# A change to a kernel

A Trainium2 kernel in Tile for eight cores. Each change is traced through the code before it is run; then its result is given, and at the end why.

## The inputs

From the reference program:

~~~python
D_MODEL = 2048
BATCH = 1
SEQ = 512
DEPTH = 1
GRID_W = 64
ROPE_THETA = 10000.0
Q_BLOCK = 128
EPS = 1e-6
HEAD_DIM = 128
HA = 8
HKV = 2
G_A = HA // HKV
HB = 8
QK_NOPE = 128
QK_ROPE = 64
V_DIM = 128
KV_RANK = 512
QK_B = QK_NOPE + QK_ROPE
W_QA = HA * HEAD_DIM
W_KA = HKV * HEAD_DIM
W_VA = HKV * HEAD_DIM
W_QB = HB * QK_B
W_CKV = KV_RANK
W_KPE = QK_ROPE
W_IN = W_QA + W_KA + W_VA + W_QB + W_CKV + W_KPE
MIX_A = HA * HEAD_DIM
MIX_B = HB * V_DIM
MIX_W = MIX_A + MIX_B
D_FF = 4 * D_MODEL
N_MOD = 6
kernel_name = "hybrid_gqa_mla_axialrope_block"
_drawn_inputs = setup_float32
def setup_float32(seed: int = 0) -> dict:
    key = jax.random.key(0)
    ks = jax.random.split(key, 20)
    f = jnp.float32
    def w(k, shape, fan_in):
        return jax.random.normal(k, shape, f) * (fan_in ** -0.5)
    def gain(k, shape):
        return 1.0 + 0.05 * jax.random.normal(k, shape, f)
    L = DEPTH
    return {
        "x": jax.random.normal(ks[0], (BATCH, SEQ, D_MODEL), f),
        "c": jax.random.normal(ks[1], (BATCH, D_MODEL), f),
        "w_ada": w(ks[2], (L, D_MODEL, N_MOD * D_MODEL), D_MODEL),
        "b_ada": 0.02 * jax.random.normal(ks[3], (L, N_MOD * D_MODEL), f),
        "g_pre_attn": gain(ks[4], (L, D_MODEL)),
        "w_in": w(ks[5], (L, D_MODEL, W_IN), D_MODEL),
        "g_q_a": gain(ks[6], (L, HEAD_DIM)),
        "g_k_a": gain(ks[7], (L, HEAD_DIM)),
        "g_ckv": gain(ks[8], (L, KV_RANK)),
        "w_kv_b": w(ks[9], (L, KV_RANK, HB * (QK_NOPE + V_DIM)), KV_RANK),
        "g_out_a": gain(ks[10], (L, MIX_A)),
        "g_out_b": gain(ks[11], (L, MIX_B)),
        "w_out": w(ks[12], (L, MIX_W, D_MODEL), MIX_W),
        "g_post_attn": gain(ks[13], (L, D_MODEL)),
        "g_pre_mlp": gain(ks[14], (L, D_MODEL)),
        "w_mlp_in": w(ks[15], (L, D_MODEL, D_FF), D_MODEL),
        "w_mlp_out": w(ks[16], (L, D_FF, D_MODEL), D_FF),
        "g_post_mlp": gain(ks[17], (L, D_MODEL)),
    }
def setup_float32(seed=0):
    import zlib
    import numpy as np
    out = dict(_drawn_inputs(seed))
    spreads = {}
    factors = {'g_pre_attn': 7.518,
     'g_q_a': 8.0,
     'g_k_a': 8.0,
     'g_ckv': 3.505,
     'g_out_a': 3.224,
     'g_out_b': 3.352}
    for name, (base, spread) in spreads.items():
        noise = np.random.default_rng([zlib.crc32(name.encode()), seed]).standard_normal(out[name].shape)
        drawn = base * np.exp(spread * noise) if base else spread * noise
        out[name] = __import__('jax').numpy.asarray(drawn.astype(out[name].dtype))
    for name, factor in factors.items():
        out[name] = (out[name] * factor).astype(out[name].dtype)
    return out
def setup_inputs():
    return {k: jnp.asarray(v).astype(jnp.bfloat16) for k, v in setup_float32(0).items()}
~~~

## The kernel

This version passes the check below. Lines that stand in the diff are not repeated here, as marked.

~~~python
import numpy as np
import ml_dtypes
import concourse.bass as bass
from concourse import mybir
BF = mybir.dt.bfloat16
F32 = mybir.dt.float32
ALU = mybir.AluOpType
ACT = mybir.ActivationFunctionType
AX = mybir.AxisListType
RG = [list(range(8))]
ALL = ("core_a", "core_b", "hbm")
EPS = 1e-6
def input_shard_spec():
    return {
        "w_kv_b": (None, None, ALL),
        "w_mlp_in": (None, None, ALL),
        "w_mlp_out": (None, ALL, None),
    }
def _rope_np(dim):
    t = np.arange(512)
    row, col = (t // 64).astype(np.float32), (t % 64).astype(np.float32)
    half = dim // 2
    inv = np.float32(10000.0) ** (-np.arange(0, half, 2, dtype=np.float32) / np.float32(half))
    ar, ac = row[:, None] * inv, col[:, None] * inv
    ang = np.concatenate([ar, ar, ac, ac], axis=-1).astype(np.float32)
    def lay(a):
        return a.reshape(4, 128, dim).transpose(1, 0, 2).reshape(128, 4 * dim)
    return lay(np.cos(ang)).astype(np.float32), lay(np.sin(ang)).astype(np.float32)
def kernel(tc, ins, outs):
    nc = tc.nc
    V, S, G, T = nc.vector, nc.scalar, nc.gpsimd, nc.tensor
    out = outs[0]
    def gate(later, *earlier, sync=True):
        kind = mybir.DependencyClass.Sync if sync else mybir.DependencyClass.NoSync
        for e in earlier:
            tc.add_manual_dep(later.ins, e.ins.name, mybir.DependencyInfo(kind, mybir.DependencyReason.DATA), reason="pace")
    p = np.arange(128)
    ident = np.eye(128, dtype=np.float32)
    selY = np.zeros((128, 2, 32), np.float32)
    for t in range(2):
        for i in range(16):
            selY[np.arange(8) * 16 + i, t, t * 16 + i] = 1
    selB = np.zeros((128, 2, 128), np.float32)
    for r in range(2):
        for m in range(128):
            selB[2 * (m // 32) + r, r, m] = 1
    selX = np.zeros((8, 128, 2, 32), np.float32)
    for k in range(8):
        for t in range(2):
            for i in range(16):
                selX[k, 16 * k + i, t, 16 * t + i] = 1
    cb = np.concatenate([ident, selY.reshape(128, -1), selB.reshape(128, -1)], 1).astype(ml_dtypes.bfloat16)
    hh = (p[:, None] % 32 == p[None, :] % 32).astype(np.float32)
    cosA, sinA = _rope_np(128)
    cosB, sinB = _rope_np(64)
    cf = np.concatenate([np.full((128, 1), 1 / 16, np.float32), hh], 1).astype(np.float32)
    ctab = np.concatenate([cosA, sinA, cosB, sinB], 1).astype(np.float32)
    d_cb = nc.inline_tensor(cb, name="c_bf")
    d_cf = nc.inline_tensor(cf, name="c_f32")
    d_tab = nc.inline_tensor(ctab, name="c_tab")
    d_sx = nc.inline_tensor(selX.reshape(1024, 64).astype(ml_dtypes.bfloat16), name="c_selx")
    pid = nc.sync.partition_id()
    pidg = nc.gpsimd.partition_id()
    import contextlib
    es = contextlib.ExitStack()
    with es:
        sb = es.enter_context(tc.sbuf_pool(name="sb", bufs=1))
        ovp = es.enter_context(tc.sbuf_pool(name="ov", bufs=1))
        psp = es.enter_context(tc.psum_pool(name="ps", bufs=1))
        K = 1024
        def ov(shape, dt, name, kb):
            return ovp.tile(shape, dt, name=name, tag=name, offset=int(kb * K))
        def st(shape, dt=BF, name=None, tag=None, bufs=1):
            return sb.tile(shape, dt, name=name, tag=tag or name, bufs=bufs)
        def ps(name, shape, dt=F32, tag="acc"):
            return psp.tile(shape, dt, name=name, tag=tag, bufs={"acc": 4, "tp": 2, "sm": 2}[tag])
        def xchg(pairs, stream, **kw):
            with tc.collective(replica_groups=RG, shared_outs=[o[:] for o, _ in pairs], sems=len(pairs), stream=stream) as cc:
                incs = [cc.remote_dma_broadcast_einops(o[:], i, remote_sem=s, **kw) for (o, i), s in zip(pairs, cc.sems)]
                trig = list(cc.triggers)
                for (o, _), s, n in zip(pairs, cc.sems, incs):
# ... lines 82 to 87 stand in the diff
        consb = st([128, 448], BF, "consb")
        consf = st([128, 129], F32, "consf")
        wa = ins["w_ada"][0].rearrange("(p j) n -> p j n", j=16)
        ada1 = [ov([128, 4, 512], BF, f"ada1_{k}", 64 + 4 * k) for k in range(4)]
        bsl = st([128, 6], BF, "bsl")
        ba = ins["b_ada"][0]
        for k in range(4):
            DS(out=ada1[k][:, :, 0:256], in_=wa[:, 4 * k:4 * k + 4, bass.ds(pid * 256, 256)])
            DS(out=ada1[k][:, :, 256:512], in_=wa[:, 4 * k:4 * k + 4, bass.ds(pid * 256 + 2048, 256)])
            if k == 0:
                DS(out=consf[:, 0:1], in_=d_cf[:, 0:1])
                DS(out=bsl[:, 0:2], in_=ba[bass.ds(pid * 256, 256)].rearrange("(j p) -> p j", p=128))
                DS(out=bsl[:, 2:4], in_=ba[bass.ds(pid * 256 + 2048, 256)].rearrange("(j p) -> p j", p=128))
                DS(out=bsl[:, 4:6], in_=ins["g_pre_attn"][0, bass.ds(pid * 256, 256)].rearrange("(j p) -> p j", p=128))
                DS(out=consb[:, 0:128], in_=d_cb[:, 0:128])
        x = ov([128, 4, 2048], BF, "x", 0)
        xin = ins["x"][0].rearrange("(t p) d -> p t d", p=128)
        xl = [DS(out=x[:, t, :], in_=xin[:, t, :]) for t in range(4)]
        eps = st([128, 1], F32, "eps")
        V.memset(eps[:], EPS)
        ones = st([128, 128], BF, "ones")
        V.memset(ones[:], 1.0)
        identb = consb[:, 0:128]
        selYb = consb[:, 128:192].rearrange("p (t m) -> p t m", t=2)
        selBb = consb[0:8, 192:448].rearrange("p (r m) -> p r m", r=2)
        hhf = consf[:, 1:129]
        s16 = consf[:, 0:1]
        def rstd(o, ss, n, w):
            tmp = st([128, w], F32, "rstdtmp%d" % w, bufs=2)
            S.activation(tmp[:], ss, ACT.Ln, bias=eps[:, 0:1], scale=1.0 / n)
            S.activation(o, tmp[:], ACT.Exp, scale=-0.5)
        ca = st([128, 16], F32, "ca")
        ce = st([128, 16], F32, "ce")
        V.tensor_scalar(ce[:], ct[:], -1.0, 80.0, ALU.mult, ALU.min)
        S.activation(ce[:], ce[:], ACT.Exp)
        V.tensor_scalar(ce[:], ce[:], 1.0, None, ALU.add)
        V.reciprocal(ce[:], ce[:])
        V.tensor_tensor(ca[:], ce[:], ct[:], ALU.mult)
        chi = st([128, 16], BF, "chi")
        clo = st([128, 16], BF, "clo")
        V.tensor_copy(chi[:], ca[:])
        V.tensor_tensor(clo[:], ca[:], chi[:], ALU.subtract)
        crep = st([128, 16, 32], BF, "crep")
        V.tensor_copy(crep[:, :, 0:16], chi[:].unsqueeze(2).broadcast_to([128, 16, 16]))
        V.tensor_copy(crep[:, :, 16:32], clo[:].unsqueeze(2).broadcast_to([128, 16, 16]))
        def matvec(tiles, name):
            acc = ps("mv_" + name, [128, 512], tag="sm")
            for k in range(4):
# ... lines 136 to 145 stand in the diff
        modp = st([128, 4], F32, "modp")
        V.tensor_tensor(modp[:], mps[:], bsl[:, 0:4], ALU.add)
# ... lines 148 to 153 stand in the diff
        W = ov([128, 16, 520], BF, "W", 96)
        wi = ins["w_in"][0].rearrange("(c p) n -> p c n", p=128)
        for k in range(2):
            cs = slice(8 * k, 8 * k + 8)
            for d in (DS(out=W[:, cs, 0:64], in_=wi[:, cs, bass.ds(pid * 64 + 1024, 64)]),
# ... lines 159 to 205 stand in the diff
            T.matmul(bps[:], lhsT=shrep[c], rhs=W[:, c, 0:136], start=(c == 0), stop=(c == 15))
            for t in range(4):
                T.matmul(psS[t][:], lhsT=xT[:, c, 128 * t:128 * t + 128], rhs=W[:, c, 0:136], start=(c == 0), stop=(c == 15))
        bias = st([128, 456], F32, "bias")
        S.copy(bias[:, 0:136], bps[:])
# ... lines 211 to 229 stand in the diff
            if first is not None:
                gate(d, first)
            if len(big) >= 3:
                gate(d, big[-3])
            big.append(d)
# ... lines 235 to 240 stand in the diff
            for k in range(4):
                for mm in range(2):
                    off = 2048 * (2 + 2 * gcp + mm)
                    bulk(out=tiles[k][:, :, 256 * mm:256 * mm + 256], in_=wa[:, 4 * k:4 * k + 4, bass.ds(pid * 256 + off, 256)])
            ada2.append(tiles)
        brow = ov([1, 4, 256], BF, "brow", 155)
        grow = ov([1, 3, 256], BF, "grow", 157)
        for k, m in enumerate((2, 3, 4, 5)):
            gate(DS(out=brow[:, k, :], in_=ba[bass.ds(pid * 256 + 2048 * m, 256)].unsqueeze(0)), big[-4])
        for k, nm in enumerate(("g_post_attn", "g_pre_mlp", "g_post_mlp")):
            gate(DS(out=grow[:, k, :], in_=ins[nm][0, bass.ds(pid * 256, 256)].unsqueeze(0)), big[-4])
        gate(DS(out=consb[:, 128:448], in_=d_cb[:, 128:448]), big[-4])
# ... lines 253 to 261 stand in the diff
            bulk(out=W1[c // 4][:, 2 * (c % 4):2 * (c % 4) + 2, :], in_=w1in[:, 2 * c:2 * c + 2, :])
        W2 = [ov([128, 4, 2048], BF, f"W2_{k}", 16 * k) for k in range(2)]
        w2in = ins["w_mlp_out"][0].rearrange("(c p) n -> p c n", p=128)
# ... lines 265 to 279 stand in the diff
            E.tensor_tensor(a[:], src, ctab_, ALU.mult)
            E.tensor_tensor(b[:], src, stab_, ALU.mult)
            f = D // 4
            av = a[:].rearrange("p t (h w f) -> p (t h) w f", w=2, f=f)
            bv = b[:].rearrange("p t (h w f) -> p (t h) w f", w=2, f=f)
# ... lines 285 to 295 stand in the diff
        kpf = st([128, 4, 64], F32, "kpf")
# ... lines 297 to 302 stand in the diff
            S.activation(junk[:, 0:128], kaf[:, t, :], ACT.Square, accum_out=ssk[:, t:t + 1])
        rstd(rk[:], ssk[:], 128, 4)
        for t in range(4):
# ... lines 306 to 464 stand in the diff
            hs = st([128, 4, 128], BF, "h2s", bufs=2)
# ... lines 466 to 500 stand in the diff
            of = ov([128, 512], F32, f"of{hf}", 104 + 2 * hf)
            V.scalar_tensor_tensor(of[:], yps[:], ry[:, 0:1], grows[:, 3, :], ALU.mult, ALU.mult)
            ob = ov([128, 512], BF, f"ob{hf}", 108 + hf)
            V.tensor_tensor(ob[:], of[:], x1s[hf][:], ALU.add)
            og = ov([128, 8, 512], BF, f"og{hf}", (112.5, 134.5)[hf])
            xchg([(og, ob[:])], "o", repeat="R p f -> S p R f")
            for q in range(4):
                for tt in range(2):
                    r0 = 256 * hf + 128 * tt
# ... lines 510 to 524 stand in the diff
~~~

## The check

Each version is built for the chip and then run in the instruction-level simulator with its race detector on. The run must end, and the outputs must be finite and agree with the reference within bounds. A version can fail by a data race, a semaphore race, a deadlock, NaN or inf, wrong values, a read of memory that it has not written, or a refusal by the build. The simulator fills memory that was never written with NaN and refuses most reads of bytes that still belong to an earlier tile. Tile gives a tile its slot at its first write; tiles of one tag take their slots in the order in which the code first writes them, while other ready work may be reordered; a deadlock over slots is found when the kernel is built. The race detector takes semaphore waits and drains, with what follows from them, as order. Queue order serves between TensorE's matmuls and transposes, except in the row-tile case below; on another engine it does not order a compute instruction's write after an earlier compute instruction's read, whatever the distance. It also counts as data races, when nothing orders them, two engines on one PSUM bank and 32-partition quadrant, reads included; two matmuls from different row tiles of one tiling mode into one bank and quadrant; and two Pool instructions in which different Q7 cores both read or both write the same 16 partitions, the cores being counted from each operand's start partition. A wait on an engine's compute instruction covers its earlier compute instructions. Most reads of SBUF or PSUM bytes last written under another tensor's name are refused, padding included.

## Change 1, to the kernel above

~~~diff
--- before.py
+++ after.py
@@ -82,6 +82,8 @@
                     cc.wait_inc(s, n, acquire=[o[:]])
             return trig
         nc.scalar.preload_act_table_set("natural_log_exp_and_others")
+        ET = mybir.EngineType
+        es.enter_context(tc.manual_schedule(engines={ET.PE, ET.Activation, ET.DVE, ET.Pool}))
         DS = nc.sync.dma_start
         ct = st([128, 16], BF, "ct")
         DS(out=ct[:], in_=ins["c"][0, :].rearrange("(p j) -> p j", j=16))
@@ -136,10 +138,34 @@
                 for q in range(4):
                     T.matmul(acc[32 * q:32 * q + 32, :], lhsT=crep[:, 4 * k + q, :], rhs=tiles[k][:, q, :],
                              start=(k == 0), stop=(k == 3))
-            rows = st([128, 512], F32, "mvrows")
+            rows = ov([128, 512], F32, "mvrows" + name, 36 if name == "a" else 29)
             V.tensor_copy(rows[:], acc[:])
             return rows
+        n_ev = [0]
+        def evac(o, i, scale=None, e=None):
+            n_ev[0] += 1
+            if e == "S" or (e is None and n_ev[0] % 2):
+                if scale is None:
+                    return S.copy(o, i)
+                return S.activation(o, i, ACT.Copy, scale=scale)
+            if scale is None:
+                return V.tensor_copy(o, i)
+            return V.tensor_scalar(o, i, scale, None, ALU.mult)
+        xT = ov([128, 16, 512], BF, "xT", 16)
+        ssx = st([128, 4], F32, "ssx")
+        rx = st([128, 4], F32, "rx")
+        junkx = ov([128, 2048], BF, "junkx", 32)
+        junk = st([128, 512], BF, "junk")
+        def xsq(t):
+            S.activation(junkx[:], x[:, t, :], ACT.Square, accum_out=ssx[:, t:t + 1])
+        def xtr(t, gs, e):
+            for g in gs:
+                tp = ps("xtp", [128, 4, 128], BF, tag="tp")
+                for c in range(4):
+                    T.transpose(tp[:, c, :], x[:, t, (4 * g + c) * 128:(4 * g + c + 1) * 128], identb)
+                evac(xT[:, 4 * g:4 * g + 4, 128 * t:128 * t + 128], tp[:], e=e[g % len(e)])
         rows = matvec(ada1, "a")
+        xsq(0)
         mps = ps("mps", [128, 4], tag="sm")
         for k in range(4):
             T.matmul(mps[:, k:k + 1], lhsT=rows[:, 128 * k:128 * k + 128], rhs=s16, start=True, stop=True)
@@ -148,6 +174,14 @@
         modw = V.scalar_tensor_tensor(modp[:, 2:4], modp[:, 2:4], 1.0, bsl[:, 4:6], ALU.add, ALU.mult)
         modall = st([128, 8, 4], F32, "modall")
         xchg([(modall, modp[:])], None, repeat="R p f -> S p R f")
+        xtr(0, range(4), "V")
+        xsq(1)
+        xtr(1, range(4), "V")
+        xtr(2, range(4), "SV")
+        xtr(3, range(4), "SV")
+        xsq(2)
+        xsq(3)
+        rstd(rx[:], ssx[:], 2048, 4)
         shbf = st([128, 16], BF, "shbf")
         V.tensor_copy(shbf[:].rearrange("p (r j) -> p r j", j=2), modall[:, :, 0:2])
         shrep = [shbf[:, c:c + 1].broadcast_to([128, 128]) for c in range(16)]
@@ -159,47 +193,24 @@
                       DS(out=W[:, cs, 64:128], in_=wi[:, cs, bass.ds(pid * 64 + 3072, 64)]),
                       DS(out=W[:, cs, 128:136], in_=wi[:, cs, bass.ds(pid * 8 + 3584, 8)])):
                 gate(d, modw)
+        DS(out=W[:, :, 136:264], in_=wi[:, :, bass.ds(pid * 128, 128)])
+        gqk = st([128, 2, 128], BF, "gqk")
+        DS(out=gqk[:, 0, :], in_=ins["g_q_a"][0, :].partition_broadcast(128))
+        DS(out=gqk[:, 1, :], in_=ins["g_k_a"][0, :].partition_broadcast(128))
+        tab = ov([128, 1536], F32, "tab", 112.5)
+        DS(out=tab[:], in_=d_tab[:, :])
         DS(out=W[:, :, 264:520], in_=wi[:, :, bass.ds(pid * 192 + 1536, 256)])
-        lastw = DS(out=W[:, :, 136:264], in_=wi[:, :, bass.ds(pid * 128, 128)])
         gcol = st([128, 2], BF, "gcol")
         DS(out=gcol[:, 0:1], in_=ins["g_out_a"][0, bass.ds(pid * 128, 128)].unsqueeze(1))
         DS(out=gcol[:, 1:2], in_=ins["g_out_b"][0, bass.ds(pid * 128, 128)].unsqueeze(1))
         gckv = st([128, 4], BF, "gckv")
         DS(out=gckv[:], in_=ins["g_ckv"][0].rearrange("(j p) -> p j", p=128))
-        gqk = st([128, 2, 128], BF, "gqk")
-        DS(out=gqk[:, 0, :], in_=ins["g_q_a"][0, :].partition_broadcast(128))
-        DS(out=gqk[:, 1, :], in_=ins["g_k_a"][0, :].partition_broadcast(128))
         gcolf = st([128, 2], F32, "gcolf")
+        gckvf = st([128, 4], F32, "gckvf")
+        for c in range(16):
+            (V if c % 4 != 3 else G).tensor_scalar(xT[:, c, :], xT[:, c, :], modall[:, c // 2, 2 + c % 2:3 + c % 2], None, ALU.mult)
         G.tensor_copy(gcolf[:], gcol[:])
-        gckvf = st([128, 4], F32, "gckvf")
         G.tensor_copy(gckvf[:], gckv[:])
-        tab = ov([128, 1536], F32, "tab", 112.5)
-        ltab = DS(out=tab[:], in_=d_tab[:, :])
-        xT = ov([128, 16, 512], BF, "xT", 16)
-        ssx = st([128, 4], F32, "ssx")
-        rx = st([128, 4], F32, "rx")
-        junkx = ov([128, 2048], BF, "junkx", 32)
-        junk = st([128, 512], BF, "junk")
-        n_ev = [0]
-        def evac(o, i, scale=None):
-            n_ev[0] += 1
-            if n_ev[0] % 2:
-                if scale is None:
-                    return S.copy(o, i)
-                return S.activation(o, i, ACT.Copy, scale=scale)
-            if scale is None:
-                return V.tensor_copy(o, i)
-            return V.tensor_scalar(o, i, scale, None, ALU.mult)
-        for t in range(4):
-            S.activation(junkx[:], x[:, t, :], ACT.Square, accum_out=ssx[:, t:t + 1])
-            for g in range(4):
-                tp = ps("xtp", [128, 4, 128], BF, tag="tp")
-                for c in range(4):
-                    T.transpose(tp[:, c, :], x[:, t, (4 * g + c) * 128:(4 * g + c + 1) * 128], identb)
-                V.tensor_copy(xT[:, 4 * g:4 * g + 4, 128 * t:128 * t + 128], tp[:])
-        rstd(rx[:], ssx[:], 2048, 4)
-        for c in range(16):
-            V.tensor_scalar(xT[:, c, :], xT[:, c, :], modall[:, c // 2, 2 + c % 2:3 + c % 2], None, ALU.mult)
         psS = [ps(f"psS{t}", [128, 136]) for t in range(4)]
         bps = ps("bps", [128, 136], tag="sm")
         for c in range(16):
@@ -211,19 +222,28 @@
         kvs = st([128, 4, 136], BF, "kvs")
         for t in range(4):
             kvw = V.scalar_tensor_tensor(kvs[:, t, :], psS[t][:], rx[:, t:t + 1], bias[:, 0:136], ALU.mult, ALU.add)
+        t_cA = tab[:, 0:512].rearrange("p (t d) -> p t d", t=4)
+        t_sA = tab[:, 512:1024].rearrange("p (t d) -> p t d", t=4)
+        t_cB = tab[:, 1024:1280].rearrange("p (t d) -> p t d", t=4)
+        t_sB = tab[:, 1280:1536].rearrange("p (t d) -> p t d", t=4)
+        gtab = [ov([128, 4, 128], F32, f"gtab{k}", 118.5 + 2 * k) for k in range(4)]
         kvg = ov([128, 8, 4, 136], BF, "kvg", 134.5)
         xchg([(kvg, kvs[:])], None, repeat="R p t f -> S p R t f")
-        bpq = ps("bpq", [128, 320], tag="sm")
-        for c in range(16):
-            T.matmul(bpq[:], lhsT=shrep[c], rhs=W[:, c, 136:456], start=(c == 0), stop=(c == 15))
-        S.copy(bias[:, 136:456], bpq[:])
-        psQ = [ps(f"psQ{t}", [128, 320]) for t in range(4)]
-        for c in range(16):
-            for t in range(4):
-                T.matmul(psQ[t][:], lhsT=xT[:, c, 128 * t:128 * t + 128], rhs=W[:, c, 136:456], start=(c == 0), stop=(c == 15))
-        qf = ov([128, 4, 320], F32, "qf", 144)
-        for t in range(4):
-            V.scalar_tensor_tensor(qf[:, t, :], psQ[t][:], rx[:, t:t + 1], bias[:, 136:456], ALU.mult, ALU.add)
+        for k in range(2):
+            gb = gqk[:, k, :].unsqueeze(1).broadcast_to([128, 4, 128])
+            G.tensor_tensor(gtab[2 * k][:], t_cA, gb, ALU.mult)
+            G.tensor_tensor(gtab[2 * k + 1][:], t_sA, gb, ALU.mult)
+        def proj(c0, c1, nm):
+            bp = ps("b" + nm, [128, c1 - c0], tag="sm")
+            for c in range(16):
+                T.matmul(bp[:], lhsT=shrep[c], rhs=W[:, c, c0:c1], start=(c == 0), stop=(c == 15))
+            S.copy(bias[:, c0:c1], bp[:])
+            def run(t):
+                acc = ps("p" + nm, [128, c1 - c0])
+                for c in range(16):
+                    T.matmul(acc[:], lhsT=xT[:, c, 128 * t:128 * t + 128], rhs=W[:, c, c0:c1], start=(c == 0), stop=(c == 15))
+                return acc
+            return run
         big = []
         def bulk(first=None, **kw):
             d = DS(**kw)
@@ -235,6 +255,9 @@
             return d
         wkv = st([128, 4, 256], BF, "wkv")
         bulk(first=kvw, out=wkv[:], in_=ins["w_kv_b"][0].rearrange("(c p) n -> p c n", p=128))
+        wo = ov([128, 2, 2048], BF, "wo", 126.5)
+        for h in range(2):
+            bulk(out=wo[:, h, :], in_=ins["w_out"][0, bass.ds(pid * 128 + 1024 * h, 128), :])
         ada2 = []
         for gcp in range(2):
             tiles = [ov([128, 4, 512], BF, f"ada2_{gcp}_{k}", 64 + 16 * gcp + 4 * k) for k in range(4)]
@@ -253,9 +276,6 @@
         gate(DS(out=consf[:, 1:129], in_=d_cf[:, 1:129]), big[-4])
         selX_ = st([128, 2, 32], BF, "selX")
         gate(DS(out=selX_[:].rearrange("p a b -> p (a b)"), in_=d_sx[bass.ds(pid * 128, 128), :]), big[-4])
-        wo = ov([128, 2, 2048], BF, "wo", 126.5)
-        for h in range(2):
-            bulk(out=wo[:, h, :], in_=ins["w_out"][0, bass.ds(pid * 128 + 1024 * h, 128), :])
         W1 = [ov([128, 8, 1024], BF, "W1a", 32), ov([128, 8, 1024], BF, "W1b", 48)]
         w1in = ins["w_mlp_in"][0].rearrange("(c p) n -> p c n", p=128)
         for c in range(8):
@@ -265,15 +285,6 @@
         for k in range(2):
             for m in range(4):
                 bulk(out=W2[k][:, m, :], in_=w2in[:, 4 * k + m, :])
-        t_cA = tab[:, 0:512].rearrange("p (t d) -> p t d", t=4)
-        t_sA = tab[:, 512:1024].rearrange("p (t d) -> p t d", t=4)
-        t_cB = tab[:, 1024:1280].rearrange("p (t d) -> p t d", t=4)
-        t_sB = tab[:, 1280:1536].rearrange("p (t d) -> p t d", t=4)
-        gtab = [ov([128, 4, 128], F32, f"gtab{k}", 118.5 + 2 * k) for k in range(4)]
-        for k in (1, 0):
-            gb = gqk[:, k, :].unsqueeze(1).broadcast_to([128, 4, 128])
-            G.tensor_tensor(gtab[2 * k][:], t_cA, gb, ALU.mult)
-            G.tensor_tensor(gtab[2 * k + 1][:], t_sA, gb, ALU.mult)
         def rope(o, src, ctab_, stab_, D, E, nm):
             a = st([128, 4, D], F32, "ropeA%d" % D, bufs=1)
             b = st([128, 4, D], F32, "ropeB%d" % D, bufs=1)
@@ -285,11 +296,27 @@
             oview = o.rearrange("p t (h w f) -> p (t h) w f", w=2, f=f)
             E.tensor_tensor(oview[:, :, 0, :], av[:, :, 0, :], bv[:, :, 1, :], ALU.subtract)
             E.tensor_tensor(oview[:, :, 1, :], av[:, :, 1, :], bv[:, :, 0, :], ALU.add)
-        def tpose4(dst, src, D):
+        def tpose4(dst, src, D, e):
             tp = ps("tp4", [128, 512], BF, tag="tp")
             for t in range(4):
                 T.transpose(tp[0:D, 128 * t:128 * t + 128], src(t), identb)
-            evac(dst, tp[0:D, :])
+            evac(dst, tp[0:D, :], e=e)
+        qaf = ov([128, 4, 128], F32, "qaf", 144)
+        qproj = proj(136, 264, "qa")
+        for t in range(4):
+            acc = qproj(t)
+            V.scalar_tensor_tensor(qaf[:, t, :], acc[:], rx[:, t:t + 1], bias[:, 136:264], ALU.mult, ALU.add)
+        ssq = st([128, 4], F32, "ssq")
+        rq = st([128, 4], F32, "rq")
+        for t in range(4):
+            S.activation(junk[:, 0:128], qaf[:, t, :], ACT.Square, accum_out=ssq[:, t:t + 1])
+        rstd(rq[:], ssq[:], 128, 4)
+        scA = st([128, 4], F32, "scA")
+        nscA = st([128, 4], F32, "nscA")
+        S.activation(scA[:], rq[:], ACT.Copy, scale=128 ** -0.5)
+        S.activation(nscA[:], rq[:], ACT.Copy, scale=-(128 ** -0.5))
+        qar = st([128, 4, 128], BF, "qar")
+        rope(qar[:], qaf[:], gtab[0][:], gtab[1][:], 128, V, "qa")
         grp = (pidg // 4) * 2
         kaf = ov([128, 4, 128], F32, "kaf", 149)
         va = st([128, 4, 128], BF, "va")
@@ -297,6 +324,8 @@
         G.tensor_copy(kaf[:].rearrange("p t (r c) -> p r t c", r=2), kvg[:, bass.ds(grp, 2), :, 0:64])
         G.tensor_copy(kpf[:].rearrange("p t (r c) -> p r t c", r=8), kvg[:, :, :, 128:136])
         G.tensor_copy(va[:].rearrange("p t (r c) -> p r t c", r=2), kvg[:, bass.ds(grp + 4, 2), :, 0:64])
+        kpr = st([128, 4, 64], BF, "kpr")
+        rope(kpr[:], kpf[:], t_cB, t_sB, 64, G, "kp")
         ssk = st([128, 4], F32, "ssk")
         rk = st([128, 4], F32, "rk")
         for t in range(4):
@@ -306,159 +335,169 @@
             S.activation(kaf[:, t, :], kaf[:, t, :], ACT.Copy, scale=rk[:, t:t + 1])
         kar = st([128, 4, 128], BF, "kar")
         rope(kar[:], kaf[:], gtab[2][:], gtab[3][:], 128, V, "ka")
-        kaT = st([128, 512], BF, "kaT")
-        tpose4(kaT[:], lambda t: kar[:, t, :], 128)
-        ssc = st([128, 4], F32, "ssc")
-        rc = st([128, 4], F32, "rc")
-        for t in range(4):
-            S.activation(junk[:, 0:512].rearrange("p (r c) -> p r c", r=8), kvg[:, :, t, 64:128], ACT.Square, accum_out=ssc[:, t:t + 1])
-        rstd(rc[:], ssc[:], 512, 4)
+        qproj = proj(264, 456, "qb")
+        qaT = st([128, 512], BF, "qaT")
+        tpose4(qaT[:], lambda t: qar[:, t, :], 128, "V")
         ckT = ov([128, 4, 512], BF, "ckT", 151)
         for c in range(4):
             tp = ps("tpc", [128, 512], BF, tag="tp")
             for t in range(4):
                 for e in range(2):
                     T.transpose(tp[64 * e:64 * e + 64, 128 * t:128 * t + 128], kvg[:, 2 * c + e, t, 64:128], identb)
-            evac(ckT[:, c, :], tp[:], gckvf[:, c:c + 1])
+            evac(ckT[:, c, :], tp[:], gckvf[:, c:c + 1], e="S")
+        ssc = st([128, 4], F32, "ssc")
+        rc = st([128, 4], F32, "rc")
+        for t in range(4):
+            S.activation(junk[:, 0:512].rearrange("p (r c) -> p r c", r=8), kvg[:, :, t, 64:128], ACT.Square, accum_out=ssc[:, t:t + 1])
+        rstd(rc[:], ssc[:], 512, 4)
+        kaT = st([128, 512], BF, "kaT")
+        tpose4(kaT[:], lambda t: kar[:, t, :], 128, "V")
         kvb = st([128, 4, 256], BF, "kvb")
-        for t in range(4):
+        def kvmm(t, e):
             acc = ps("kvps", [128, 256])
             for c in range(4):
                 T.matmul(acc[:], lhsT=ckT[:, c, 128 * t:128 * t + 128], rhs=wkv[:, c, :], start=(c == 0), stop=(c == 3))
-            evac(kvb[:, t, :], acc[:], rc[:, t:t + 1])
-        kpr = st([128, 4, 64], BF, "kpr")
-        rope(kpr[:], kpf[:], t_cB, t_sB, 64, G, "kp")
+            evac(kvb[:, t, :], acc[:], rc[:, t:t + 1], e=e)
+        qn = st([128, 4, 128], BF, "qn")
+        qpf = ov([128, 4, 64], F32, "qpf", 146)
+        def qbp(t):
+            acc = qproj(t)
+            V.scalar_tensor_tensor(qn[:, t, :], acc[:, 0:128], rx[:, t:t + 1], bias[:, 264:392], ALU.mult, ALU.add)
+            V.scalar_tensor_tensor(qpf[:, t, :], acc[:, 128:192], rx[:, t:t + 1], bias[:, 392:456], ALU.mult, ALU.add)
         kpT = st([64, 512], BF, "kpT")
         knT = st([128, 512], BF, "knT")
-        tpose4(kpT[:], lambda t: kpr[:, t, :], 64)
-        tpose4(knT[:], lambda t: kvb[:, t, 0:128], 128)
-        ssq = st([128, 4], F32, "ssq")
-        rq = st([128, 4], F32, "rq")
-        for t in range(4):
-            S.activation(junk[:, 0:128], qf[:, t, 0:128], ACT.Square, accum_out=ssq[:, t:t + 1])
-        rstd(rq[:], ssq[:], 128, 4)
-        scA = st([128, 4], F32, "scA")
-        nscA = st([128, 4], F32, "nscA")
-        V.tensor_scalar(scA[:], rq[:], 128 ** -0.5, None, ALU.mult)
-        V.tensor_scalar(nscA[:], rq[:], -(128 ** -0.5), None, ALU.mult)
-        qar = st([128, 4, 128], BF, "qar")
-        rope(qar[:], qf[:, :, 0:128], gtab[0][:], gtab[1][:], 128, V, "qa")
-        qn = st([128, 4, 128], BF, "qn")
-        S.copy(qn[:], qf[:, :, 128:256])
-        qpr = st([128, 4, 64], BF, "qpr")
-        rope(qpr[:], qf[:, :, 256:320], t_cB, t_sB, 64, G, "qp")
-        qaT = st([128, 512], BF, "qaT")
         qnT = st([128, 512], BF, "qnT")
         qpT = st([64, 512], BF, "qpT")
-        tpose4(qaT[:], lambda t: qar[:, t, :], 128)
-        tpose4(qnT[:], lambda t: qn[:, t, :], 128)
-        tpose4(qpT[:], lambda t: qpr[:, t, :], 64)
+        qpr = st([128, 4, 64], BF, "qpr")
         mrow = ov([1, 4, 256], F32, "mrow", 108.25)
-        for gcp in range(2):
+        msend = ov([1, 4, 256], BF, "msend", 144)
+        mgat = ov([8, 1024], BF, "mgat", 149)
+        grows = ov([128, 4, 512], BF, "grows", 96)
+        xown = st([128, 2, 512], BF, "xown")
+        def gates_mv(gcp):
             rows = matvec(ada2[gcp], f"b{gcp}")
+            return rows
+        def gates_row(gcp, rows):
             rps = ps("rps", [1, 512], tag="sm")
             T.matmul(rps[:], lhsT=s16, rhs=rows[:], start=True, stop=True)
             V.tensor_tensor(mrow[:, 2 * gcp:2 * gcp + 2, :].rearrange("p a b -> p (a b)"), rps[:], brow[:, 2 * gcp:2 * gcp + 2, :].rearrange("p a b -> p (a b)"), ALU.add)
-        msend = ov([1, 4, 256], BF, "msend", 144)
-        V.tensor_tensor(msend[:, 0, :], mrow[:, 0, :], grow[:, 0, :], ALU.mult)
-        V.tensor_copy(msend[:, 1, :], mrow[:, 1, :])
-        V.scalar_tensor_tensor(msend[:, 2, :], mrow[:, 2, :], 1.0, grow[:, 1, :], ALU.add, ALU.mult)
-        V.tensor_tensor(msend[:, 3, :], mrow[:, 3, :], grow[:, 2, :], ALU.mult)
-        mgat = ov([8, 1024], BF, "mgat", 149)
-        xchg([(mgat, msend[:].rearrange("p a b -> p (a b)"))], None, repeat="R p f -> S (R p) f")
-        grows = ov([128, 4, 512], BF, "grows", 96)
-        for m in range(4):
+        def gates_send():
+            G.tensor_tensor(msend[:, 0, :], mrow[:, 0, :], grow[:, 0, :], ALU.mult)
+            G.tensor_copy(msend[:, 1, :], mrow[:, 1, :])
+            V.scalar_tensor_tensor(msend[:, 2, :], mrow[:, 2, :], 1.0, grow[:, 1, :], ALU.add, ALU.mult)
+            V.tensor_tensor(msend[:, 3, :], mrow[:, 3, :], grow[:, 2, :], ALU.mult)
+            xchg([(mgat, msend[:].rearrange("p a b -> p (a b)"))], None, repeat="R p f -> S (R p) f")
+        def gates_bc(m):
             gp = ps("gp", [128, 512], tag="sm")
             for q in range(2):
                 T.matmul(gp[:, 256 * q:256 * q + 256], lhsT=selBb[:, q, :], rhs=mgat[:, 256 * m:256 * m + 256], start=True, stop=True)
             evac(grows[:, m, :], gp[:])
-        xown = st([128, 2, 512], BF, "xown")
-        for hf in range(2):
+        def xownf(hf, e):
             gp = ps("xo", [128, 512], tag="sm")
-            for q in range(4):
-                for t in range(2):
+            for t in range(2):
+                for q in range(4):
                     T.matmul(gp[32 * q:32 * q + 32, :], lhsT=selX_[:, t, :], rhs=x[:, 2 * hf + t, 512 * q:512 * q + 512], start=(t == 0), stop=(t == 1))
-            evac(xown[:, hf, :], gp[:])
+            evac(xown[:, hf, :], gp[:], e=e)
         scB = 192 ** -0.5
         rls = st([128, 2, 4], F32, "rls")
-        def attend(h, hf):
-            PT = ov([128, 4, 256], BF, f"PT{h}{hf}", 100 + 2 * h)
-            for tt in range(2):
-                t = 2 * hf + tt
-                qs = slice(128 * t, 128 * t + 128)
-                s_ps = ps("s_ps", [128, 512])
-                if h == 0:
-                    T.matmul(s_ps[:], lhsT=qaT[:, qs], rhs=kaT[:], start=True, stop=True)
-                else:
-                    T.matmul(s_ps[:], lhsT=qnT[:, qs], rhs=knT[:], start=True, stop=False)
-                    T.matmul(s_ps[:], lhsT=qpT[:, qs], rhs=kpT[:], start=False, stop=True)
-                mx = st([128, 1], F32, "mx", bufs=4)
-                V.reduce_max(mx[:], s_ps[:], axis=AX.X)
-                nm = st([128, 1], F32, "nm", bufs=4)
-                V.tensor_scalar(nm[:], mx[:], nscA[:, t:t + 1] if h == 0 else -scB, None, ALU.mult)
-                P = st([128, 512], BF, "P", bufs=2)
-                ls = st([128, 1], F32, "ls", bufs=4)
-                S.activation(P[:], s_ps[:], ACT.Exp, bias=nm[:, 0:1], scale=scA[:, t:t + 1] if h == 0 else scB, accum_out=ls[:, 0:1])
-                V.reciprocal(rls[:, h, t:t + 1], ls[:])
-                tp = ps("tpp", [128, 4, 128], BF, tag="tp")
-                for c in range(4):
-                    T.transpose(tp[:, c, :], P[:, 128 * c:128 * c + 128], identb)
-                evac(PT[:, :, 128 * tt:128 * tt + 128], tp[:])
+        Ps, PTs, oTs, zrs = {}, {}, {}, {}
+        def score(u):
+            h, t = u // 4, u % 4
+            qs = slice(128 * t, 128 * t + 128)
+            s_ps = ps("s_ps", [128, 512])
+            if h == 0:
+                T.matmul(s_ps[:], lhsT=qaT[:, qs], rhs=kaT[:], start=True, stop=True)
+            else:
+                T.matmul(s_ps[:], lhsT=qnT[:, qs], rhs=knT[:], start=True, stop=False)
+                T.matmul(s_ps[:], lhsT=qpT[:, qs], rhs=kpT[:], start=False, stop=True)
+            mx = st([128, 1], F32, "mx", bufs=4)
+            V.reduce_max(mx[:], s_ps[:], axis=AX.X)
+            nm = st([128, 1], F32, "nm", bufs=4)
+            V.tensor_scalar(nm[:], mx[:], nscA[:, t:t + 1] if h == 0 else -scB, None, ALU.mult)
+            P = st([128, 512], BF, "P", bufs=3)
+            ls = st([128, 1], F32, "ls", bufs=8)
+            S.activation(P[:], s_ps[:], ACT.Exp, bias=nm[:, 0:1], scale=scA[:, t:t + 1] if h == 0 else scB, accum_out=ls[:, 0:1])
+            Ps[u] = (P, ls)
+        def trans(u, e):
+            h, t = u // 4, u % 4
+            P, ls = Ps[u]
+            if t % 2 == 0:
+                PTs[u // 2] = st([128, 4, 256], BF, "PT", bufs=2)
+            tp = ps("tpp", [128, 4, 128], BF, tag="tp")
+            for c in range(4):
+                T.transpose(tp[:, c, :], P[:, 128 * c:128 * c + 128], identb)
+            evac(PTs[u // 2][:, :, 128 * (t % 2):128 * (t % 2) + 128], tp[:], e=e)
+            V.reciprocal(rls[:, h, t:t + 1], ls[:])
+        def pv(g):
+            h = g // 2
             o_ps = ps("o_ps", [128, 256])
             for c in range(4):
-                T.matmul(o_ps[:], lhsT=va[:, c, :] if h == 0 else kvb[:, c, 128:256], rhs=PT[:, c, :], start=(c == 0), stop=(c == 3))
+                T.matmul(o_ps[:], lhsT=va[:, c, :] if h == 0 else kvb[:, c, 128:256], rhs=PTs[g][:, c, :], start=(c == 0), stop=(c == 3))
             oT = st([128, 256], BF, "oT", bufs=2)
             sq = st([128, 256], BF, "sq", bufs=2)
             V.tensor_scalar(oT[:], o_ps[:], gcolf[:, h:h + 1], None, ALU.mult)
             S.activation(sq[:], o_ps[:], ACT.Square)
-            zs = [ov([128, 2050], BF, f"zs{h}{hf}{tt}", 64 + 4.125 * (2 * h + tt)) for tt in range(2)]
-            zr = [ov([128, 2050], BF, f"zr{h}{hf}{tt}", 80.5 + 4.125 * (2 * h + tt) if h * 2 + tt < 3 else 104) for tt in range(2)]
-            for tt in range(2):
-                r = rls[:, h, 2 * hf + tt:2 * hf + tt + 1]
-                sp = ps("ssp", [128, 1], tag="tp")
-                T.matmul(sp[:], lhsT=sq[:, 128 * tt:128 * tt + 128], rhs=ones[:, 0:1], start=True, stop=True)
-                V.tensor_scalar(zs[tt][:, 2048:2049], sp[:], r, r, ALU.mult, ALU.mult)
-                V.tensor_copy(zs[tt][:, 2049:2050], ones[:, 0:1])
-                for n in range(4):
-                    acc = ps("zacc", [128, 512])
-                    T.matmul(acc[:], lhsT=oT[:, 128 * tt:128 * tt + 128], rhs=wo[:, h, 512 * n:512 * n + 512], start=True, stop=True)
-                    evac(zs[tt][:, 512 * n:512 * n + 512], acc[:], r)
+            zs = [ov([128, 2050], BF, f"zs{g}{tt}", (0, 0, 8.125, 80.5)[g] + 4.0625 * tt) for tt in range(2)]
+            oTs[g] = (oT, sq, zs)
+        def zproj(g, tt):
+            h = g // 2
+            oT, sq, zs = oTs[g]
+            t = 2 * (g % 2) + tt
+            r = rls[:, h, t:t + 1]
+            sp = ps("ssp", [128, 1], tag="tp")
+            T.matmul(sp[:], lhsT=sq[:, 128 * tt:128 * tt + 128], rhs=ones[:, 0:1], start=True, stop=True)
+            V.tensor_scalar(zs[tt][:, 2048:2049], sp[:], r, r, ALU.mult, ALU.mult)
+            V.tensor_copy(zs[tt][:, 2049:2050], ones[:, 0:1])
+            for n in range(4):
+                acc = ps("zacc", [128, 512])
+                T.matmul(acc[:], lhsT=oT[:, 128 * tt:128 * tt + 128], rhs=wo[:, h, 512 * n:512 * n + 512], start=True, stop=True)
+                evac(zs[tt][:, 512 * n:512 * n + 512], acc[:], r)
+        ZR = [[16.25, 20.375, 24.5, 104], [64, 68.125, 72.25, 76.375]]
+        def zsend(g):
+            h, hf = g // 2, g % 2
+            zs = oTs[g][2]
+            zr = [ov([128, 2050], BF, f"zr{g}{tt}", ZR[hf][2 * h + tt]) for tt in range(2)]
             xchg([(zr[tt], zs[tt][:]) for tt in range(2)], "z", rearrange="R (S i) c -> S (R i) c")
-            return zr
+            zrs[g] = zr
         def row_rstd(src, o, nm):
             ss = st([128, 1], F32, "rr", bufs=2)
             S.activation(junk[:], src, ACT.Square, accum_out=ss[:])
             hp = ps("hp", [128, 1], tag="tp")
             T.matmul(hp[:], lhsT=hhf, rhs=ss[:], start=True, stop=True)
             rstd(o, hp[:], 2048, 1)
-        x1s, h2g = [], []
-        def post(hf, zrs):
+        x1s, h2g = {}, {}
+        def post(hf):
             ssz = ps("ssz", [128, 2], tag="tp")
             psz = []
             for h in range(2):
+                zr = zrs[2 * h + hf]
                 pz = ps(f"pz{h}", [128, 512], tag="sm")
                 for tt in range(2):
                     for q in range(4):
-                        T.matmul(pz[32 * q:32 * q + 32, :], lhsT=selYb[:, tt, :], rhs=zrs[h][tt][:, 512 * q:512 * q + 512], start=(tt == 0), stop=(tt == 1))
+                        T.matmul(pz[32 * q:32 * q + 32, :], lhsT=selYb[:, tt, :], rhs=zr[tt][:, 512 * q:512 * q + 512], start=(tt == 0), stop=(tt == 1))
                 for tt in range(2):
                     for q in range(4):
-                        T.matmul(ssz[32 * q:32 * q + 32, h:h + 1], lhsT=selYb[:, tt, :], rhs=zrs[h][tt][:, 2048:2049], start=(tt == 0), stop=(tt == 1))
+                        T.matmul(ssz[32 * q:32 * q + 32, h:h + 1], lhsT=selYb[:, tt, :], rhs=zr[tt][:, 2048:2049], start=(tt == 0), stop=(tt == 1))
                 psz.append(pz)
             rab = st([128, 2], F32, "rab", bufs=2)
             rstd(rab[:], ssz[:], 1024, 2)
-            zt = ov([128, 512], F32, f"zt{hf}", 154.5)
+            zt = ov([128, 512], F32, f"zt{hf}", 155)
             S.activation(zt[:], psz[0][:], ACT.Copy, scale=rab[:, 0:1])
             V.scalar_tensor_tensor(zt[:], psz[1][:], rab[:, 1:2], zt[:], ALU.mult, ALU.add)
+            yield
             rz = st([128, 1], F32, "rz", bufs=2)
             row_rstd(zt[:], rz[:], "z")
-            x1 = st([128, 512], F32, f"x1_{hf}")
+            x1 = ov([128, 512], F32, f"x1_{hf}", 151 + 2 * hf)
             V.scalar_tensor_tensor(x1[:], zt[:], rz[:, 0:1], grows[:, 0, :], ALU.mult, ALU.mult)
             V.tensor_tensor(x1[:], x1[:], xown[:, hf, :], ALU.add)
+            x1s[hf] = x1
+            yield
             r2 = st([128, 1], F32, "r2", bufs=2)
             row_rstd(x1[:], r2[:], "x")
             h2 = st([128, 512], BF, "h2", bufs=1)
             V.scalar_tensor_tensor(h2[:], x1[:], r2[:, 0:1], grows[:, 2, :], ALU.mult, ALU.mult)
             V.tensor_tensor(h2[:], h2[:], grows[:, 1, :], ALU.add)
+            yield
             tp = ps("h2tp", [128, 4, 128], BF, tag="tp")
             for j in range(4):
                 T.transpose(tp[:, j, :], h2[:, 128 * j:128 * j + 128], identb)
@@ -466,35 +505,35 @@
             S.copy(hs[:], tp[:])
             hg = ov([128, 8, 4, 128], BF, f"h2g{hf}", (112.5, 134.5)[hf])
             xchg([(hg, hs[:])], "h", repeat="R p j f -> S p R j f")
-            x1s.append(x1)
-            h2g.append(hg)
+            h2g[hf] = hg
         uT = ov([128, 8, 512], BF, "uT", 142.5)
-        def mlp1(hf):
-            for m in range(8):
-                acc = ps("uacc", [128, 256])
-                for q in range(4):
-                    for j in range(4):
-                        kc = 4 * q + j
-                        T.matmul(acc[:].rearrange("p (r f) -> p r f", r=8), lhsT=W1[kc // 8][:, kc % 8, 128 * m:128 * m + 128],
-                                 rhs=h2g[hf][:, :, j, 32 * q:32 * q + 32], start=(kc == 0), stop=(kc == 15))
-                ur = st([128, 256], BF, "ur", bufs=2)
-                S.activation(ur[:].rearrange("p (t r i) -> p r t i", t=2, r=8), acc[:].rearrange("p (r t i) -> p r t i", r=8, t=2), ACT.Relu)
-                V.tensor_tensor(uT[:, m, 256 * hf:256 * hf + 256], ur[:], ur[:], ALU.mult)
-        def mlp2(hf):
-            yps = ps("Y", [128, 512], tag="sm")
-            for n in range(4):
-                ys = ov([128, 2, 512], BF, f"ys{hf}{n}", 64 + 2 * n + 8 * hf)
-                yr = ov([128, 2, 512], BF, f"yr{hf}{n}", 80 + 2 * n + 8 * hf)
-                for tt in range(2):
-                    t = 2 * hf + tt
-                    acc = ps("yacc", [128, 512])
-                    for m in range(8):
-                        T.matmul(acc[:], lhsT=uT[:, m, 128 * t:128 * t + 128], rhs=W2[m // 4][:, m % 4, 512 * n:512 * n + 512], start=(m == 0), stop=(m == 7))
-                    evac(ys[:, tt, :], acc[:])
-                xchg([(yr, ys[:])], "y", rearrange="R (S i) t c -> S (R i) t c")
-                for tt in range(2):
-                    T.matmul(yps[32 * n:32 * n + 32, :], lhsT=selYb[:, tt, :], rhs=yr[:, tt, :], start=(tt == 0), stop=(tt == 1))
-            return yps
+        def mlp1(hf, m):
+            acc = ps("uacc", [128, 256])
+            for q in range(4):
+                for j in range(4):
+                    kc = 4 * q + j
+                    T.matmul(acc[:].rearrange("p (r f) -> p r f", r=8), lhsT=W1[kc // 8][:, kc % 8, 128 * m:128 * m + 128],
+                             rhs=h2g[hf][:, :, j, 32 * q:32 * q + 32], start=(kc == 0), stop=(kc == 15))
+            ur = st([128, 256], BF, "ur", bufs=2)
+            S.activation(ur[:].rearrange("p (t r i) -> p r t i", t=2, r=8), acc[:].rearrange("p (r t i) -> p r t i", r=8, t=2), ACT.Relu)
+            V.tensor_tensor(uT[:, m, 256 * hf:256 * hf + 256], ur[:], ur[:], ALU.mult)
+        yrs, ypss = {}, {}
+        def mlp2(hf, n):
+            ys = ov([128, 2, 512], BF, f"ys{hf}{n}", 64 + 2 * n + 8 * hf)
+            yr = ov([128, 2, 512], BF, f"yr{hf}{n}", 80 + 2 * n + 8 * hf)
+            for tt in range(2):
+                t = 2 * hf + tt
+                acc = ps("yacc", [128, 512])
+                for m in range(8):
+                    T.matmul(acc[:], lhsT=uT[:, m, 128 * t:128 * t + 128], rhs=W2[m // 4][:, m % 4, 512 * n:512 * n + 512], start=(m == 0), stop=(m == 7))
+                evac(ys[:, tt, :], acc[:])
+            xchg([(yr, ys[:])], "y", rearrange="R (S i) t c -> S (R i) t c")
+            yrs[hf, n] = yr
+        def ysum(hf, n):
+            if hf not in ypss:
+                ypss[hf] = ps(f"Y{hf}", [128, 512], tag="sm")
+            for tt in range(2):
+                T.matmul(ypss[hf][32 * n:32 * n + 32, :], lhsT=selYb[:, tt, :], rhs=yrs[hf, n][:, tt, :], start=(tt == 0), stop=(tt == 1))
         def final(hf, yps):
             ry = st([128, 1], F32, "ry", bufs=2)
             row_rstd(yps[:], ry[:], "y")
@@ -510,15 +549,83 @@
                     eng = (nc.sync, nc.scalar)[tt] if hf else nc.sync
                     eng.dma_start(out=out[0, r0:r0 + 128, 512 * q:512 * q + 512].rearrange("(r i) c -> i r c", i=16),
                                   in_=og[32 * q + 16 * tt:32 * q + 16 * tt + 16, :, :])
-        zA = attend(0, 0)
-        zB = attend(1, 0)
-        post(0, [zA, zB])
-        zA = attend(0, 1)
-        zB = attend(1, 1)
-        post(1, [zA, zB])
-        mlp1(0)
-        mlp1(1)
-        y0 = mlp2(0)
-        y1 = mlp2(1)
-        final(0, y0)
-        final(1, y1)
+        score(0)
+        qbp(0)
+        score(1)
+        kvmm(0, "S")
+        trans(0, "V")
+        qbp(1)
+        kvmm(1, "S")
+        score(2)
+        trans(1, "V")
+        qbp(2)
+        pv(0)
+        score(3)
+        kvmm(2, "S")
+        trans(2, "V")
+        qbp(3)
+        rope(qpr[:], qpf[:], t_cB, t_sB, 64, G, "qp")
+        kvmm(3, "S")
+        trans(3, "V")
+        tpose4(kpT[:], lambda t: kpr[:, t, :], 64, "S")
+        tpose4(knT[:], lambda t: kvb[:, t, 0:128], 128, "V")
+        tpose4(qnT[:], lambda t: qn[:, t, :], 128, "S")
+        zproj(0, 0)
+        tpose4(qpT[:], lambda t: qpr[:, t, :], 64, "V")
+        zproj(0, 1)
+        zsend(0)
+        score(4)
+        pv(1)
+        score(5)
+        trans(4, "S")
+        rows = gates_mv(0)
+        score(6)
+        trans(5, "S")
+        pv(2)
+        gates_row(0, rows)
+        score(7)
+        zproj(2, 0)
+        trans(6, "V")
+        zproj(2, 1)
+        zsend(2)
+        trans(7, "S")
+        zproj(1, 0)
+        rows = gates_mv(1)
+        zproj(1, 1)
+        zsend(1)
+        pv(3)
+        gates_row(1, rows)
+        zproj(3, 0)
+        gates_send()
+        zproj(3, 1)
+        zsend(3)
+        xownf(0, "V")
+        xownf(1, "S")
+        for m in range(4):
+            gates_bc(m)
+        for _ in post(0):
+            pass
+        p1 = post(1)
+        next(p1)
+        for m in range(8):
+            mlp1(0, m)
+            if 1 <= m <= 3:
+                next(p1, None)
+        for m in range(8):
+            mlp1(1, m)
+        mlp2(0, 0)
+        mlp2(0, 1)
+        for n in range(2, 4):
+            mlp2(0, n)
+            ysum(0, n - 2)
+        mlp2(1, 0)
+        ysum(0, 2)
+        mlp2(1, 1)
+        ysum(0, 3)
+        final(0, ypss[0])
+        for n in range(2, 4):
+            mlp2(1, n)
+            ysum(1, n - 2)
+        ysum(1, 2)
+        ysum(1, 3)
+        final(1, ypss[1])
~~~

### Trace

1. Hunks in order.
 - Lines 82-89: `tc.manual_schedule` over PE, Activation, DVE and Pool. SP is not named.
 - `matvec`: `rows` moves to `ov` tiles `mvrowsa` (36 KiB) and `mvrowsb0`, `mvrowsb1` (29 KiB). `evac` gains `e`; `xT`, `junkx`, `xsq`, `xtr` move up.
 - x transposes move next to the modulation exchange; loads of W, gqk, tab are reordered; one in four xT scalings goes to Pool.
 - `gtab`, `proj` and the split q projection: `qaf` at 144, `qpf` at 146, `bqa` and `bqb` in tag `sm`.
 - The `wo` load moves before `ada2`.
 - Attention becomes `score`, `trans`, `pv`, `zproj`, `zsend`; P bufs 3, ls 8, PT bufs 2; zs at 0, 0, 8.125, 80.5; zr at `ZR`; `xownf`, gates and `post` become functions or generators.
 - x1 goes to `ov` 151 and 153; zt to 155; MLP split per m and n; `ysum` separate.
 - The tail fixes the full call order.

2. Manual order. Work on the four engines keeps code order; a stalled DVE instruction therefore stalls every later DVE instruction. The question for each tile is whether its first write needs a release that stands later on those queues.

3. PSUM `sm`, 2 slots. `mv_a` is copied to `rows` before `mps` is added to `bsl`; `bps`, `bqa`, `bqb` are each copied out by `S.copy` in the same call. In `post`, `pz0` and `pz1` hold both slots until `zt` is formed before the first `yield`. `Y0` and `Y1` take one each at the end. No third holder is open at any point.

4. PSUM `acc`, 4 slots, and `tp`, 2 slots. `s_ps` is read by `reduce_max` and Exp inside `score`. `qproj(t)`, `kvmm` and `zacc` each have their reader in the same call. `ssz` is read by `rstd(rab...)` before `hp` is written. These close, provided the readers themselves can run.

5. Rotating SBUF tags. The order is score 0, 1, trans 0, score 2, trans 1, score 3, trans 2, trans 3; at most two P are live against three. PT: the third, in `trans(4)`, needs group 0 released, and `pv(0)` is earlier; the fourth, in `trans(6)`, needs `pv(1)`, also earlier. oT: `pv(2)` needs group 0's projections, which are above it; `pv(3)` follows both `zproj(1, ...)` calls. All three are satisfied by call order.

6. New offsets, in KiB. x `[128, 4, 2048]` BF is 4·2048·2 = 16384 bytes: 0 to 16. xT is 16 to 32. A zs tile is 2050·2 = 4100 bytes, 4.004. So zs00 is 0 to 4.004, zs01 is 4.0625 to 8.066; group 1 repeats these; group 2 spans 8.125 to 16.191; group 3 spans 80.5 to 88.57. Groups 0 to 2 thus lie over x.

7. Are the readers of x finished when group 0 is written? The early ones are: `xsq` and `xtr` come long before. The remaining reader is `xownf`: `T.matmul(gp[32 * q:32 * q + 32, :], lhsT=selX_[:, t, :], rhs=x[:, 2 * hf + t, 512 * q:512 * q + 512], ...)`. It reads all four row tiles of x. In the tail `xownf(0, "V")` and `xownf(1, "S")` stand after `zsend(3)`. `zproj(0, 0)` stands after `tpose4(qnT...)`, far earlier. The removed code had the `xown` loop before the first `attend`, with zs at 64, so that ordering went with this change.

8. Following it on the machine. `zproj(0, 0)`, g = 0, tt = 0: PE writes `sp`; then `V.tensor_scalar(zs[tt][:, 2048:2049], sp[:], r, r, ALU.mult, ALU.mult)` is the first write of zs00 and must get bytes 0 to 4100. They belong to x until its release, which depends on every accessor, the `xownf` matmuls included. DVE waits there.

9. Can PE reach `xownf` meanwhile? After `zproj(0, 0)` PE needs `zacc` slots: four at most, and every evacuation writes the same unallocated zs00. Next `tpose4(qpT...)` evacuates on "V", behind the stalled DVE instruction; `score(4)` needs qpT. So PE stops before `xownf`, x is never released, and DVE never moves. The cycle is: zs00 first write → release of x → `xownf` on PE → DVE evacuations → zs00 first write.

10. Could something else break the cycle? SP is free to be reordered, but no DMA reads x on behalf of `xownf`. `selX_` is loaded through a gate on `big[-4]` and does not move the matmuls. A second name for x is not created in any printed line; `xownf` closes over `x = ov([128, 4, 2048], BF, "x", 0)`. The cycle stands.

11. If the overlap were instead granted without the wait, `xownf` would read bytes last written by zs: a refused read. That is the lesser alternative, since overlapping `ov` tiles elsewhere (`W1a` over `junkx`, `ada2` over `ada1`) rest on the release.

12. W2 adds to the pressure: W2[0] is 0 to 16 and W2[1] 16 to 32, with their loads written before `zs`, `zr` at 16.25 and `mvrowsb0` at 29. If W2[1] were given its bytes as soon as xT is finished, zr00 would wait for `mlp2`. Whether the SP order does that is partly in omitted lines; nothing is rested on it.

13. Other overlaps. zr at 64 to 80.38 lies over `ada2` group 0 and the start of group 1, whose `matvec` calls run in `gates_mv(0)` and `gates_mv(1)` before `zsend(1)`. zs of group 3 at 80.5 lies over `ada2` group 1, read in `gates_mv(1)` before `zproj(3, 0)`. zr at 104 ends at 108.004, below mrow at 108.25. x1 at 151 to 155 covers ckT, finished at `kvmm(3)`. zt at 155 to 157 covers brow, last read in `gates_row(1)`. msend at 144 covers qaf, read by the rope before. These are sound.

14. Operand legality. The new Pool work (`G.tensor_scalar` on xT, `G.tensor_tensor` and `G.tensor_copy` for msend) touches SBUF only, as the Trainium skill's PSUM page requires of GpSimd. Each PSUM evacuation is on ACT or DVE.

15. Weighing. The x/zs00 cycle is met on every schedule, because all of its links are on manually ordered engines, and it is found over slots at build time. A refused read of x is second. The forecast is a deadlock centred on `zproj(0, 0)` waiting for x while `xownf` stands behind it.

Verdict before the run: it deadlocks (chance of passing: 6 in 100).

### Result

The version deadlocked.

~~~text
concourse.bass_interp.DeadlockException: Deadlock detected!
Tile ssp_968 (needed by I-969, InstMatmult from kernel.py::448) is waiting for a slot of tag 'tp' of pool 'ps' (bufs=2); all of that tag's slots are held by ssp_946, tp4_962.
Tile W2_0_494 (needed by I-496, InstDMACopy from kernel.py::249) is waiting for a slot of tag 'W2_0' (without tag= or offset=, a tile's tag is its name) of pool 'ov' (bufs=1); live tiles on the bytes of that tag's free slots: x_132.
If the tiles on a line above must be live at the same time, raise bufs= for their tag or give some of them another tag.
If tiles on the same bytes must be live at the same time, give one of them other bytes, for example with offset= or a larger ring window.
Core 0, ins I-499, InstDMACopy from kernel.py::249 deadlocked waiting for instruction I-496, InstDMACopy from kernel.py::249 to complete in instruction I-499
Core 0, ins I-500, InstDMACopy from kernel.py::249 deadlocked waiting for instruction I-497, InstDMACopy from kernel.py::249 to complete in instruction I-500
Core 0, ins I-948, InstTensorScalarPtr from kernel.py::449 deadlocked waiting for instruction I-496, InstDMACopy from kernel.py::249 to start in instruction I-948
Core 0, ins I-949, InstTensorCopy from kernel.py::450 deadlocked waiting for instruction I-948, InstTensorScalarPtr from kernel.py::449 to start in instruction I-949
Core 0, ins I-952, InstTensorScalarPtr from kernel.py::153 deadlocked waiting for instruction I-949, InstTensorCopy from kernel.py::450 to start in instruction I-952
Core 0, ins I-955, InstActivation from kernel.py::150 deadlocked waiting for instruction I-496, InstDMACopy from kernel.py::249 to start in instruction I-955
Core 0, ins I-958, InstTensorScalarPtr from kernel.py::153 deadlocked waiting for instruction I-952, InstTe
~~~

## Trying a fix

Tile W2_0_494 (I-496, kernel.py::249) waits for x_132, whose last readers are the `xownf` matmuls. I-948 waits for I-496 to start; `zs[tt][:, 2048:2049]` fits it. Both tiles lie from 0 KiB, and overlapping tiles keep their first writes in program order: x, W2_0, zs00. zs00 therefore needs the last use of W2_0 too, in `mlp2`. Steps 8 and 9 hold for x; the W2 link closes a second cycle. The ssp_968 line follows from the stall; the message is cut. The change set this off with zs at `(0, 0, 8.125, 80.5)` and `xownf` last. W2_1 at 16 to 32 does the same to zr at 16.25 to 28.5 and `mvrowsb0` at 29. A repair puts `xownf` before `zproj(0, 0)` and the W2 loads after those tiles; this keeps the new offsets.

~~~diff
--- before.py
+++ after.py
@@ -283,7 +283,4 @@
         W2 = [ov([128, 4, 2048], BF, f"W2_{k}", 16 * k) for k in range(2)]
         w2in = ins["w_mlp_out"][0].rearrange("(c p) n -> p c n", p=128)
-        for k in range(2):
-            for m in range(4):
-                bulk(out=W2[k][:, m, :], in_=w2in[:, 4 * k + m, :])
         def rope(o, src, ctab_, stab_, D, E, nm):
             a = st([128, 4, D], F32, "ropeA%d" % D, bufs=1)
@@ -571,4 +568,6 @@
         tpose4(knT[:], lambda t: kvb[:, t, 0:128], 128, "V")
         tpose4(qnT[:], lambda t: qn[:, t, :], 128, "S")
+        xownf(0, "V")
+        xownf(1, "S")
         zproj(0, 0)
         tpose4(qpT[:], lambda t: qpr[:, t, :], 64, "V")
@@ -600,10 +599,11 @@
         zproj(3, 1)
         zsend(3)
-        xownf(0, "V")
-        xownf(1, "S")
         for m in range(4):
             gates_bc(m)
         for _ in post(0):
             pass
+        for k in range(2):
+            for m in range(4):
+                bulk(out=W2[k][:, m, :], in_=w2in[:, 4 * k + m, :])
         p1 = post(1)
         next(p1)
~~~

Every reader of x now precedes zs00, and W2 is first written after zs, zr and `mvrowsb1`, whose readers stand before it in the code. `xownf` needs only x and selX_, whose gate hangs on `ada2` loads, and one of two `sm` slots, freed in the call. The remaining risk is what the deadlock hid: four "z" exchanges are now sent before the first read of a zr tile, and the left-out lines may hold another order. Passing is more likely than not. Chance of passing: 66 in 100.

The patched version passed the check.

The run confirms that `xownf` before `zproj(0, 0)` and the W2 loads after `post(0)` together clear the deadlock; neither was run alone, and the patched version was not run on a chip. It cures the fault and keeps the manual order and the new offsets. It gives up the early place of the W2 loads, which zs and zr on the same bytes rule out. By the printed first writes, they could also stand right after `gates_row(1, rows)`, with W2_1 waiting for the reads in `post(0)`; that was not run. The try's words on readers before W2 hold for the zr tiles of half 0; those of half 1, at 64 and up, are read later, in `post(1)`, but do not lie on W2's bytes.

## Why change 1 failed

Tiles placed by offset on the same bytes keep their first writes in program order, each waiting for the last use of the earlier ones. This is Tile's rule; it applies across tags.

The earlier kernel was protected by zs from 64 up: no printed tile was first written after W2 on those bytes, and the `xown` loop before the first `attend`, which W2_0 waits for, needs no W2. No engine was held to code order either. In change 1 the order is x, W2_0, zs00. The x cycle runs through the fixed order of PE and DVE. The W2 cycle needs no fixed order: zs00 waits for `mlp2`, whose input comes from the rows sent out of zs.

On a chip. The build stops while the instructions are being ordered, so no program exists and nothing reaches a chip.

The trace in hindsight. The forecast was right. Steps 7 to 9 decided it: x's late reader `xownf`, and a DVE stalled on zs00. The chain lacked W2's place between x and zs00.

Step 9, "`score(4)` needs qpT. So PE stops": PE stopped earlier, at ssp_968, for a `tp` slot.
Step 12, "partly in omitted lines; nothing is rested on it": the W2 loads are printed and precede `zs`; W2_0 is in the cycle.

Step 11's refused read did not arise; the patched version runs `xownf` before any zs. Step 12's doubt about zr behind W2[1] is absent there too, since the W2 loads come after `post(0)`.

To carry over. When a change lays new tiles over old bytes, list every tile on those bytes in order of first write, prefetched weights included. Check that no tile's last use has to wait, through data, slots or an engine order fixed by hand, for the first write of a later tile on its bytes.
